# A change to a kernel

A Trainium2 kernel in raw Bass. Each change is traced through the code before it is run; then its result is given, and at the end why.

## The inputs

From the reference program:

~~~python
D_MODEL = 1024
BATCH = 1
SEQ = 512
DEPTH = 1
N_META = 16
D_MIX = 2 * D_MODEL
D_SSD = D_MIX // 2
SSD_HEAD_DIM = 64
SSD_HEADS = D_SSD // SSD_HEAD_DIM
SSD_GROUPS = 2
SSD_HEADS_PER_GROUP = SSD_HEADS // SSD_GROUPS
SSD_STATE = 128
SSD_CONV = 4
SSD_CHUNK = 256
D_XBC = D_SSD + 2 * SSD_GROUPS * SSD_STATE
D_S5 = D_MIX - D_SSD
S5_GROUP_WIDTH = 16
S5_GROUPS = D_S5 // S5_GROUP_WIDTH
S5_STATE = 64
D_FF = 4 * D_MODEL
D_IN_PROJ = D_SSD + D_XBC + SSD_HEADS + D_S5
NORM_EPS = 1e-5
DT_MIN = 0.001
DT_MAX = 0.1
_first_inputs = first_inputs
_narrow_inputs = first_inputs
DEPTH_2 = 2
CTX_LEN = 256
GRID_W = 64
CONV_DIM = 512
CONV_K = 31
NA_HEADS = 8
HEAD_DIM = 64
NA_DIM = NA_HEADS * HEAD_DIM
NA_KH_MAX = 8
NA_KW = 16
ROPE_THETA = 10000.0
FFN_DIM = 2816
FFN_CONV_K = 3
N_BRANCH = 2
EPS = 1e-6
GLU_END = 2 * CONV_DIM
QKV_END = GLU_END + 3 * NA_DIM
IN_DIM = QKV_END + N_BRANCH * D_MODEL
_drawn_inputs = setup_inputs
def setup_inputs(seed=0):
    out = dict(first_inputs(seed))
    for name, value in second_inputs(seed + 1).items():
        if name != "x":
            out[name + "_2"] = value
    return out
def setup_inputs(seed=0):
    import zlib
    import numpy as np
    out = dict(_drawn_inputs(seed))
    spreads = {}
    factors = {'lam_re': 6.675,
     'ctx_2': 2.748,
     'norm1_g_2': 8.0,
     'conv_dw_b_2': 8.0,
     'conv_ln_g_2': 8.0,
     'conv_ln_b_2': 8.0,
     'na_rpb_2': 8.0,
     'norm2_g_2': 6.392,
     'ffn_dw_b_2': 6.896,
     'final_norm_g_2': 2.837}
    for name, (base, spread) in spreads.items():
        noise = np.random.default_rng([zlib.crc32(name.encode()), seed]).standard_normal(out[name].shape)
        drawn = base * np.exp(spread * noise) if base else spread * noise
        out[name] = jnp.asarray(drawn.astype(out[name].dtype))
    for name, factor in factors.items():
        out[name] = (out[name] * factor).astype(out[name].dtype)
    return out
~~~

## The kernel

This version passes the check below. Parts that the changes do not touch are left out, as marked.

~~~python
import itertools
import math
import numpy as np
import concourse.bass as bass
import concourse.mybir as mybir
from concourse.alu_op_type import AluOpType as ALU
F32 = mybir.dt.float32
F32R = mybir.dt.float32r
ACT = mybir.ActivationFunctionType
AX = mybir.AxisListType
P = 128
DM = 1024
NT = DM // P
# ... lines 14 to 25 left out
NPAIR = S5_G // 2
# ... lines 27 to 34 left out
NH, DH = 8, 64
# ... lines 36 to 41 left out
R = 4
# ... lines 43 to 70 left out
CONST = {"ident": 0, "ones": 128, "ones512": 256, "tri": 384, "rot": 512, "cos": 640, "sin": 1152, "keep": 1664}
NCONST = 1664 + NCH * CHUNK
class Steps:
    def __init__(self, sem, names, first=0):
        self.sem, self.names, self.n = sem, names, len(names)
# ... lines 76 to 82 left out
    def past(self, step, i=0, back=0):
        return (i + (self.first + CREDIT - back)) * self.n + self.names.index(step) + 1
def build(nc, A, out, ud, yd, pd):
# ... lines 86 to 96 left out
    wraw = at("wraw", [P, R, 8, P], 0)
    whi = at("whi", [P, R, 8, P], 16 * K, F32R)
    wlo = at("wlo", [P, R, 8, P], 32 * K, F32R)
# ... lines 100 to 107 left out
    O_HH = O_X + 2 * XB
    O_HL = O_HH + 16 * K
    hhi = at("hhi", [P, NT, SEQ], O_HH, F32R)
    h1 = at("h1", [P, NT, SEQ], O_HH)
    hlo = at("hlo", [P, NT, SEQ], O_HL, F32R)
# ... lines 113 to 123 left out
    SC = O_KC + 8 * K
    ps = nc.alloc_psum_tensor("ps", [P, 8, 512], F32)
    ident = cst[:, CONST["ident"]:CONST["ident"] + P]
    ones = cst[:, CONST["ones"]:CONST["ones"] + P]
    ones512 = cst[:, CONST["ones512"]:CONST["ones512"] + P]
# ... lines 129 to 133 left out
    def col(name, k=0):
        return vec[:, bass.ds(VEC[name][0] + k, 1)]
    def colr(name, n, k=0):
        return vec[:, VEC[name][0] + k:VEC[name][0] + k + n]
# ... lines 138 to 140 left out
    unit_done = [sem(f"unit_done{s}") for s in range(R)]
    acc_free = [sem(f"acc_free{s}") for s in range(R)]
# ... lines 143 to 178 left out
    def split_hi(act, g, i=0, rb=0):
# ... lines 180 to 183 left out
        act.wait_ge(unit_done[s], rnd + 1)
        act.activation(whi[:, s], wraw[:, s], ACT.Copy).then_inc(hi_done[s], 1)
    def split_lo(pool, g, i=0, rb=0):
# ... lines 187 to 190 left out
        pool.tensor_tensor(wlo[:, s], wraw[:, s], whi[:, s].bitcast(F32), ALU.subtract).then_inc(lo_done[s], 1)
    def pool_units(pool, U, n, per=4):
# ... lines 193 to 196 left out
    def act_units(act, U, n, per=4):
        def body(i):
            for j in range(per):
                split_hi(act, U + j + R, i, per // R)
        loop(act, min(n, (N_UNITS - R - U) // per), body)
    def parts_of(s, T, wide):
        if not wide:
            return [(s, 0, T)]
        return [(2 * s, 0, T)] if T <= 512 else [(2 * s, 0, HALF), (2 * s + 1, HALF, TM)]
    def hi_split(pe, g, i, rb):
        pe.wait_ge(hi_done[slot(g, i, rb)[0]], split_round(g, i, rb) + 1)
    def lo_split(pe, g, i, rb):
# ... lines 209 to 215 stand in the diff
        def product(w, x, kt, start, stop):
            parts = [(s + R * (kt // 4), 0, T)] if dual else parts_of(s, T, wide)
            for bank, a, b in parts:
                last = pe.matmul(ps[:, bank, 0:b - a], w[:, s, kt], x[:, kt, c0 + a:c0 + b], start=start, stop=stop)
            if more:
                last = second(pe, s, w, more[x is xl], kt, start, stop)
# ... lines 222 to 231 stand in the diff
        for kt in range(nk):
            last = product(wlo, xh, kt, False, kt % 4 == 3 if dual else kt == nk - 1)
        last.then_inc(unit_done[s], 1)
    def second(pe, s, w, part, kt, start, stop):
        return pe.matmul(ps[:, R + s, 0:CTX], w[:, s, kt], part[:, kt], start=start, stop=stop)
    def pe_quad(pe, g, i, rb, xh, xl, T, nk=8, hi=None, lo=None, wide=False, c0=0, more=None, between=None, held=None, early=None):
        tail = nk - 2
        def product(j, w, x, kt, start=False, stop=False):
            s = slot(g + j, i, rb)[0]
            for bank, a, b in parts_of(s, T, wide):
                last = pe.matmul(ps[:, bank, 0:b - a], w[:, s, kt], x[:, kt, c0 + a:c0 + b], start=start, stop=stop)
            if more:
                last = second(pe, s, w, more[x is xl], kt, start, stop)
            return last
        if whole(g):
            for kt in range(tail):
                if hi is not None:
                    hi(pe, kt)
                for j in range(R):
# ... lines 251 to 253 left out
                    product(j, wraw, xh, kt, start=kt == 0)
            if between:
                between()
            for j in range(R):
                for kt in range(tail, nk):
                    if j == 0 and hi is not None:
                        hi(pe, kt)
                    last = product(j, wraw, xh, kt, stop=kt == nk - 1)
                last.then_inc(unit_done[slot(g + j, i, rb)[0]], 1)
# ... lines 263 to 266 left out
        for kt in range(tail):
# ... lines 268 to 272 left out
            for j in units:
                if kt == 0:
                    ready(j)
                product(j, whi, xh, kt, start=kt == 0)
            if lo is not None:
                lo(pe, kt)
            for j in units:
                product(j, whi, xl, kt)
            if kt:
                for j in units:
                    if kt == 1:
                        lo_split(pe, g + j, i, rb)
                    product(j, wlo, xh, kt - 1)
# ... lines 286 to 294 left out
        for j in range(R):
# ... lines 296 to 304 left out
            if slot(g + j)[0] != held:
                last.then_inc(unit_done[slot(g + j, i, rb)[0]], 1)
    def read_out(g, i=0, rb=0, back=0):
        return slot(g, i, rb)[1] + 2 - back
    def all_freed(eng, U):
        for s in range(R):
            eng.wait_ge(acc_free[s], (U - 1 - s) // R + 2 if U > s else 1)
# ... lines 312 to 341 left out
    def norm_act(act, n, T, eps, split=True, shift=None, dst=None, sums=6, one=False):
        norm_root_act(act, n, T, eps, sums)
        if T > 512:
            act.wait_ge(n_row.sem, n_row.past("row", n))
            act.activation(flat(nrs[:, 0:T], T), ps[:, 6:8, 0:HALF], ACT.Copy).then_inc(n_root.sem, 1)
# ... lines 347 to 349 left out
    def norm_root_act(act, n, T, eps, sums=6):
# ... lines 351 to 357 left out
    def norm_hi_act(act, n, kt, T, shift=None, dst=None, one=False):
        act.wait_ge(n_t.sem, n_t.past("t", t_before[n] + kt))
        b = shift(kt) if shift else 0.0
        act.activation((x1 if one else (dst or (xhi, xlo))[0])[:, kt, 0:T], ntt[:, kt % 2, 0:T], ACT.Identity, bias=b).then_inc(n_hi.sem, 1)
    def raw_hi_act(act, n, kt, src, g, dst):
        act.activation(dst[:, kt, 0:SEQ], src(kt), ACT.Copy, scale=g(kt)).then_inc(n_hi.sem, 1)
# ... lines 364 to 368 left out
    def raw_lo_dve(dve, n, kt, src, g, hi, lo):
        dve.wait_ge(n_hi.sem, n_hi.past("hi", hi_before[n] + kt))
        dve.scalar_tensor_tensor(lo[:, kt, 0:SEQ], src(kt), g(kt), hi[:, kt, 0:SEQ].bitcast(F32), ALU.mult, ALU.subtract).then_inc(n_lo.sem, 1)
# ... lines 372 to 374 left out
    def norm_sums_pe(pe, n, T, bank=6):
# ... lines 376 to 387 left out
    def norm_dve(dve, n, src, T, gain, split=True, shift=None, dst=None, one=False):
# ... lines 389 to 409 left out
        for kt in range(NT):
            dve.scalar_tensor_tensor(src(kt), src(kt), gain(kt), r, ALU.mult, ALU.mult).then_inc(n_fin.sem, 1)
        dve.drain()
    def norm_scale_dve(dve, n, src, T, gain, shift=None, dst=None, one=False, also=None):
# ... lines 414 to 420 left out
        for kt in range(NT):
# ... lines 422 to 425 left out
            if not one:
                b = shift(kt) if shift else 0.0
                dve.scalar_tensor_tensor(ylo[:, kt, 0:T], t(kt), b, yhi[:, kt, 0:T].bitcast(F32),
                                         ALU.add, ALU.subtract).then_inc(n_lo.sem, 1)
# ... lines 430 to 447 left out
                    lo=lambda pe, kt: pe.wait_ge(n_lo.sem, n_lo.past("lo", lo_before[NORM[name]] + kt)))
# ... lines 449 to 471 left out
        pe_quad(pe, U_U, 0, 0, xhi, xlo, TM, wide=True, **normed("mix"))
        loop_u(U_U + R, 1, TM)
        pe_unit(pe, U_DT, 0, 0, xhi, xlo, TM, wide=True)
        loop_u(U_XBC, 3, TM)
        loop_u(U_Z, 2, SEQ, N_META)
    def proj_act(act):
        for m in range(NT):
            s, rnd = slot(U_U + m)
            act.wait_ge(unit_done[s], rnd + 2)
            if m >= 2:
                act.wait_ge(s_uw[m % 2], 16 * (m // 2))
            act.activation(uk[:, m % 2].rearrange("p k (a c) -> p a c k", a=2),
                           ps[:, 2 * s:2 * s + 2, 0:HALF].rearrange("p a (c k) -> p a c k", k=LB), ACT.Copy).then_inc(acc_free[s], 1)
            split_hi(act, U_U + m + R)
            act.wait_ge(acc_free[s], read_out(U_U + m))
            act.dma_start(ud[m], uk[:, m % 2].rearrange("p k c -> p (k c)")).then_inc(s_uw[m % 2], 16)
        s, rnd = slot(U_DT)
        act.wait_ge(unit_done[s], rnd + 2)
        act.activation(flat(dtx[:, :], TM), ps[0:16, 2 * s:2 * s + 2, 0:HALF], ACT.Identity, bias=col("dtb")[0:16]).then_inc(acc_free[s], 1)
        act.activation(sp1[:, 0:1], col("alog")[0:16], ACT.Exp).then_inc(s_dta.sem, 1)
# ... lines 492 to 495 left out
        act.activation(dty[:, :], dty[:, :], ACT.Ln, bias=1.0).then_inc(s_dta.sem, 1)
# ... lines 497 to 500 left out
        for m in range(XBC_TILES):
            s, rnd = slot(U_XBC + m)
            act.wait_ge(unit_done[s], rnd + 2)
# ... lines 504 to 506 left out
            act.activation(flat(cac[:, m % 2], TM), acc(s, TM), ACT.Identity, scale=col("cw3", m), bias=col("cb", m)).then_inc(acc_free[s], 1)
# ... lines 508 to 511 left out
        def z_body(i):
            for j in range(4):
                s, rnd = slot(U_Z + j, i, 1)
                act.wait_ge(unit_done[s], rnd + 2)
# ... lines 516 to 518 left out
    def proj_dve(dve):
# ... lines 520 to 536 left out
        for m in range(XBC_TILES):
            j = m % 4
            dve.wait_ge(acc_free[(U_XBC + m) % R], read_out(U_XBC + m))
# ... lines 540 to 574 left out
    def ada_cols(act, a):
        act.wait_ge(f_c.sem, f_c.past("cols", a))
        cols = ps[:, turned_bank(a), 0:24].rearrange("p (j a c) -> p a j c", j=4, a=3)
        act.activation(mod[:, :].rearrange("p l m c -> p (l m c)")[:, 24 * a:24 * a + 24].rearrange("p (a j c) -> p a j c", a=3, j=4),
                       cols, ACT.Copy).then_inc(f_r.sem, 1)
# ... lines 580 to 677 left out
        for kt in range(NT):
# ... lines 679 to 725 left out
    def ssd_keep_act(act, c):
# ... lines 727 to 729 left out
        act.activation(btok[:, :], ps[:, 2, 0:256].rearrange("p (a b) -> p a b", a=2), ACT.Copy).then_inc(d_bt.sem, 1)
# ... lines 731 to 761 left out
        for kt in range(NT):
# ... lines 763 to 784 left out
    def ssd_clamp_dve(dve, c, q):
        dve.wait_ge(d_bc.sem, d_bc.past("bc", 4 * (c - 1) + q))
        dve.tensor_tensor(wd[:, c % 2, heads_of(q)], ps[:, 4 + q % 2].rearrange("p (h l) -> p h l", h=4),
                          adt[:, c, 0, heads_of(q)].unsqueeze(2).to_broadcast([P, 4, CHUNK]), ALU.min).then_inc(d_min.sem, 1)
# ... lines 789 to 794 left out
    def ssd_x_dve(dve, c):
        dve.wait_ge(d_xt.sem, d_xt.past("xt", c))
        last = dve.tensor_tensor(xdt[:, :], ps[:, 0:2].rearrange("p a (h d) -> p (a h) d", d=HEAD),
                                 adt[:, c, 1].unsqueeze(2).to_broadcast([P, 16, HEAD]), ALU.mult)
        if c:
            dve.wait_ge(d_tb.sem, d_tb.past("tb", c))
            dve.tensor_tensor(cbm[:, :], ps[:, 2, 256:512].rearrange("p (a b) -> p a b", a=2),
                              tri.unsqueeze(1).to_broadcast([P, 2, CHUNK]), ALU.mult).then_inc(d_cb.sem, 1)
# ... lines 803 to 817 left out
    def ssd_dve(dve):
# ... lines 819 to 827 left out
        for c in range(1, NCH):
# ... lines 829 to 841 left out
            for g in range(2):
                dve.wait_ge(d_w.sem, d_w.past("w", 2 * (c - 1) + g))
                w = wd[:, c % 2, group(g)]
                dve.tensor_tensor(w, w, cbm[:, g].unsqueeze(1).to_broadcast([P, 8, CHUNK]), ALU.mult).then_inc(d_wm.sem, 1)
# ... lines 846 to 855 left out
        for kt in range(NT):
            raw_lo_dve(dve, NORM["ssd"], kt, ysrc, g1("g_ssd"), hhi, hlo)
    ysrc = lambda kt: Y[:, kt]
    def add_pe(pe, U, n, xh, xl, T, nk=8, hi=None, lo=None, more=None):
        pe_quad(pe, U, 0, 0, xh, xl, T, nk, hi=hi, lo=lo, more=more)
        loop(pe, n - 1, lambda i: [pe_unit(pe, U + R + j, i, 1, xh, xl, T, nk, more=more) for j in range(4)])
    def add_unit_dve(dve, g, i, rb, m, dst, T, gate=None, other=None, r=None):
        s, rnd = slot(g, i, rb)
        dve.wait_ge(unit_done[s], rnd + 2)
# ... lines 865 to 876 left out
    def add_dve(dve, U, n, dst, T, gate=None, other=None):
        loop(dve, n, lambda i: [add_unit_dve(dve, U + j, i, 1, i * 4 + j, dst, T, gate, other) for j in range(4)])
        dve.drain()
    def add_norm_dve(dve, U, n, dst, T, gate=None):
# ... lines 881 to 885 left out
    def add_norm_act(act, U, n, src, T):
        added = lambda e, kt: e.wait_ge(acc_free[(U + kt) % R], read_out(U + kt))
# ... lines 888 to 967 left out
    def s5_sin_act(act):
        act.wait_ge(e_pv.sem, e_pv.past("angle"))
        act.activation(q(SN), q(RR), ACT.Sin)
        act.activation(q(CN), q(Q1), ACT.Sin, bias=col("halfpi"), scale=-1.0).then_inc(e_pa.sem, 1)
# ... lines 972 to 995 left out
    def s5_powers_dve(dve):
# ... lines 997 to 1023 left out
        wide = lambda x: x.unsqueeze(2).to_broadcast([P, NPAIR, 16])
# ... lines 1025 to 1056 left out
            eng.wait_ge(f_l.sem, f_l.past("lo", i - 2))
        eng.dma_start(yf[:, i % 2], yd[i % 2]).then_inc(s_yr[i], 16)
    def s5_tables(dve, i):
# ... lines 1060 to 1062 left out
        def product(o, n, x, w, neg):
            ta, tb, tc, td = (t[:, 0:4 * n * 16].rearrange("p (q k h) -> p q k h", q=4, k=n) for t in (t1, t2, t3, t4))
            xx = tuple(v.unsqueeze(2).to_broadcast([P, 4, n, 16]) for v in x)
            ww = tuple(v.rearrange("p k q -> p q k").unsqueeze(3).to_broadcast([P, 4, n, 16]) for v in w)
            dve.tensor_tensor(ta, xx[0], ww[0], ALU.mult)
            dve.tensor_tensor(tb, xx[1], ww[1], ALU.mult)
            dve.tensor_tensor(tc, xx[0], ww[1], ALU.mult)
            dve.tensor_tensor(td, xx[1], ww[0], ALU.mult)
            dve.drain()
            if neg:
                dve.wait_ge(f_y.sem, f_y.past("y", i, 2))
            dve.tensor_tensor(o[:, 0], ta, tb, ALU.subtract)
            if neg:
                ins = dve.scalar_tensor_tensor(o[:, 1].rearrange("p q k h -> p (q k h)"), tc.rearrange("p q k h -> p (q k h)"),
                                               -1.0, td.rearrange("p q k h -> p (q k h)"), ALU.mult, ALU.subtract)
            else:
                ins = dve.tensor_tensor(o[:, 1], tc, td, ALU.add)
            dve.drain()
            return ins
        product(ba, 8, (s5bar[:, 0, pr], s5bar[:, 1, pr]), (s5pwr[:, 0, :, pr], s5pwr[:, 1, :, pr]), False)
        product(b, 9, (cc5[:, 0, pr], cc5[:, 1, pr]), (s5pw[:, 0, :, pr], s5pw[:, 1, :, pr]), True).then_inc(f_tab.sem, 1)
# ... lines 1084 to 1116 left out
    def s5_lo(dve, i):
        dve.wait_ge(f_h.sem, f_h.past("hi", i))
        dve.tensor_tensor(hlo[:, i], yf[:, i % 2], hhi[:, i].bitcast(F32), ALU.subtract).then_inc(f_l.sem, 1)
# ... lines 1120 to 1179 left out
    def s5_pe(pe):
# ... lines 1181 to 1183 left out
        pe.wait_ge(acc_free[g % R], read_out(g))
# ... lines 1185 to 1188 left out
        for i in range(NT):
            a = ADA_SSD + ADA_HEAD + 8 * i
            more = lambda b, e: ada_pe(pe, a + b, a + e) if i + 1 < NT else None
# ... lines 1192 to 1209 left out
    def s5_bat_act(act, i):
        b = head_bank(i)
        act.wait_ge(f_hd.sem, f_hd.past("bat", i))
        act.activation(bat[:, :], ps[:, b:b + 2].rearrange("p r (q m) -> p r q m", q=4), ACT.Copy).then_inc(f_a.sem, 1)
# ... lines 1214 to 1227 left out
    def s5_hi(act, i):
        act.wait_ge(s_yr[i], 16)
        act.activation(hhi[:, i], yf[:, i % 2], ACT.Copy).then_inc(f_h.sem, 1)
# ... lines 1231 to 1266 left out
    def glu_act(act):
        act.wait_ge(f_l.sem, f_l.past("lo", NT - 1))
        n = NORM["s5"]
        out_done = lambda e, kt: e.wait_ge(acc_free[(U_GLU + 2 * kt) % R], read_out(U_GLU + 2 * kt))
        src = lambda kt: s5o[:, kt]
        for m in range(NT):
# ... lines 1273 to 1275 left out
            act.wait_ge(unit_done[s], rnd + 2)
            act.wait_ge(acc_free[g % R], read_out(g, 0, 0, 1))
            act.activation(sgl[:, m % 2], ps[:, s, :], ACT.Sigmoid, bias=col("b_glu", m + 8)).then_inc(acc_free[s], 1)
# ... lines 1279 to 1287 left out
    def glu_dve(dve):
        n, src = NORM["s5"], lambda kt: s5o[:, kt]
        for m in range(NT):
            g = U_GLU + 2 * m
            s, rnd = slot(g)
            dve.wait_ge(unit_done[s], rnd + 2)
            dve.wait_ge(acc_free[(g + 1) % R], read_out(g + 1))
# ... lines 1295 to 1304 left out
    def out2_act(act):
        n = NORM["mlp"]
        added = lambda e, kt: e.wait_ge(acc_free[(U_OUT2 + kt) % R], read_out(U_OUT2 + kt))
# ... lines 1308 to 1312 left out
        act.wait_ge(unit_done[s], rnd + 2)
        for kt in range(NT):
# ... lines 1315 to 1326 left out
        for kt in range(NT):
# ... lines 1328 to 1330 left out
    def raw_pe(pe, U, n, xh, xl, sums, late=None):
        pe_quad(pe, U, 0, 0, xh, xl, SEQ, early=sums, between=lambda: norm_rows_pe(pe, NORM[n], SEQ), **normed(n))
# ... lines 1333 to 1344 left out
    m_v, m_h, m_l = steps("mlp_square", "v"), steps("mlp_hi", "hi"), steps("mlp_lo", "lo")
    rv = at("rv", [P, 2, SEQ], SC + 4 * K)
    def mlp_pe(pe):
        n = NORM["mlp"]
        def chunk(c, b, last=False):
# ... lines 1350 to 1355 left out
            pe_quad(pe, U_FF + 16 * b + 8, c, 4, hhi, hlo, SEQ, hi=lambda pe, kt: pe.wait_ge(m_h.sem, m_h.past("hi", c * 8 + (8 * b + kt))),
                    lo=lambda pe, kt: pe.wait_ge(m_l.sem, m_l.past("lo", c * 8 + (8 * b + kt))))
# ... lines 1358 to 1364 left out
    def mlp_act(act, context):
        act.dma_start(resc[:, :], A["ctxT"]).then_inc(s_c, 16)
        first = NORM["c0a"]
        def chunk(c):
            for m in range(8):
                act.wait_ge(acc_free[(U_FF + m) % R], read_out(U_FF + m, c, 4))
                act.wait_ge(m_l.sem, m_l.past("lo", c * 8 + m, 2))
                act.activation(rv[:, m % 2], rl[:, m % 2], ACT.Square).then_inc(m_v.sem, 1)
                split_hi(act, U_FF + m + R, c, 4)
                act.wait_ge(m_v.sem, m_v.past("v", c * 8 + m))
                act.activation(hhi[:, m], rv[:, m % 2], ACT.Copy).then_inc(m_h.sem, 1)
# ... lines 1376 to 1385 left out
        for kt in range(NT):
            norm_hi_act(act, first, kt, CTX, context.modv(0), one=True)
        for m in range(NT):
            norm_square(act, NORM["final1"], m, lambda kt: res[:, kt], SEQ,
                        lambda e, kt: e.wait_ge(acc_free[(N_B1 - 8 + kt) % R], read_out(N_B1 - 8 + kt)))
        norm_root_act(act, NORM["final1"], SEQ, "eps5")
    def mlp_dve(dve, context):
        first = NORM["c0a"]
        r = raw_row_dve(dve, NORM["mlp"])
        def scaled(c, m):
            s, rnd = slot(U_FF + m, c, 4)
            dve.wait_ge(unit_done[s], rnd + 2)
            dve.wait_ge(m_v.sem, m_v.past("v", c * 8 + m, 2))
            dve.scalar_tensor_tensor(rl[:, m % 2], ps[:, s, :], 0.0, r, ALU.max, ALU.mult).then_inc(acc_free[s], 1)
        def chunk(c):
            scaled(c, 0)
            for m in range(8):
                if m + 1 < 8:
                    scaled(c, m + 1)
                dve.wait_ge(m_h.sem, m_h.past("hi", c * 8 + m))
                dve.tensor_tensor(hlo[:, m], rv[:, m % 2], hhi[:, m].bitcast(F32), ALU.subtract).then_inc(m_l.sem, 1)
# ... lines 1407 to 1419 left out
        norm_scale_dve(dve, first, context.src, CTX, context.gain(0), context.modv(0), one=True)
# ... lines 1421 to 1436 left out
    lst = at("lst", [P, 2, 4], SC + 48 * K + 832)
    ub = at("ub", [P, 4, SEQ + 2 * PADT], SC + 32 * K)
    co = at("co", [P, 4, SEQ], O_HL)
    cn = at("cn", [P, 4, SEQ], SC + 32 * K)
    gs = at("gs", [P, 2, SEQ], O_HH + 8 * K)
    mhi = at("mhi", [P, NT, SEQ], SC, F32R)
    m1 = at("m1", [P, NT, SEQ], SC)
    mlo = at("mlo", [P, NT, SEQ], SC + 16 * K, F32R)
    gt = at("gt", [P, 2 * NT, SEQ], SC)
    mv = at("mv", [P, 2, SEQ], SC + 40 * K)
# ... lines 1447 to 1457 left out
    lsq = at("lsq", [P, 4, SEQ], SC + 40 * K)
    lmu = at("lmu", [P, SEQ], O_HH)
# ... lines 1460 to 1514 left out
    def context_values_pe(pe, p):
        for j in range(4):
            pe.wait_ge(acc_free[(p.U + 4 + j) % R], read_out(p.U + 4 + j))
# ... lines 1518 to 1521 left out
    def kv_act(act, p, then):
        n = then.norm(0)
        for kt in range(NT):
            norm_square(act, n, kt, then.src, then.T, SUMS[then.key + "a"])
        norm_root_act(act, n, then.T, "eps6")
        for j in range(4):
            s, rnd = slot(p.U + j)
            act.wait_ge(unit_done[s], rnd + 2)
            act.activation(kctx[:, j], ps[:, s, 0:p.T], ACT.Copy).then_inc(acc_free[s], 1)
            split_hi(act, p.U + j + R)
        for j in range(4):
            g = p.U + 4 + j
            s, rnd = slot(g)
            act.wait_ge(unit_done[s], rnd + 2)
            act.activation(gv[:, j], ps[:, s, 0:p.T], ACT.Copy).then_inc(acc_free[s], 1)
# ... lines 1537 to 1541 left out
        for kt in range(NT):
# ... lines 1543 to 1564 left out
    def pe_filler(pe, p, g):
# ... lines 1566 to 1568 left out
        pe.wait_ge(acc_free[(g - 2) % R], read_out(g - 2))
        o = ps[:, s % 2, 0:p.T]
        if p.one:
            for kt in range(NT):
                last = pe.matmul(o, wraw[:, s, kt], x1[:, kt, 0:p.T], start=kt == 0, stop=kt == NT - 1)
            last.then_inc(unit_done[s], 1)
            return
        for kt in range(NT):
# ... lines 1577 to 1579 left out
        for kt in range(NT):
            last = pe.matmul(o, wlo[:, s, kt], xhi[:, kt, 0:p.T], start=False, stop=kt == NT - 1)
        last.then_inc(unit_done[s], 1)
    def pe_post(pe, p, g):
# ... lines 1584 to 1587 left out
        pe.wait_ge(acc_free[g % R], read_out(g))
# ... lines 1589 to 1595 left out
    def keys_ready(pe, p, h):
        if p.lat:
            pe.wait_ge(p.x_v.sem, p.x_v.past("done", 3 * h + 1))
        else:
            for g in (p.U + 8 + 3 * h, p.U + 9 + 3 * h):
                pe.wait_ge(acc_free[g % R], read_out(g))
# ... lines 1602 to 1626 left out
    def values_pe(pe, p, n):
# ... lines 1628 to 1630 left out
        if j == 0:
            pe.wait_ge(p.x_v.sem, p.x_v.past("done", 3 * hp + 2 if p.lat else hp))
            if hp and p.one:
                pe.wait_ge(p.o_a.sem, p.o_a.past("hi", hp - 1))
            elif hp:
                pe.wait_ge(p.o_v.sem, p.o_v.past("lo", hp - 1))
# ... lines 1637 to 1645 left out
    def whole_of(p, x):
        return {id(xhi): x1, id(hhi): h1, id(mhi): m1}[id(x)] if p.one else x
    def mix_pe(pe, p):
        xh = whole_of(p, xhi)
        if p.one:
            pe_quad(pe, p.U, 0, 0, xh, xlo, p.T, between=lambda: norm_sums_pe(pe, NORM["final1"], SEQ), **normed(p.key + "a"))
            norm_rows_pe(pe, NORM["final1"], SEQ)
        elif p.l == 0:
            normed(p.key + "a")["hi"](pe, NT - 1)
            normed(p.key + "a")["lo"](pe, NT - 1)
            for j in range(R):
                pe_unit(pe, p.U + j, 0, 0, xh, xlo, p.T)
        else:
            pe_quad(pe, p.U, 0, 0, xh, xlo, p.T, **normed(p.key + "a"))
        for j in range(4):
            pe_unit(pe, p.U + R + j, 0, 0, xh, xlo, p.T)
# ... lines 1662 to 1664 left out
        for g in range(p.U + 8, p.U + 8 + PRE):
            if g < p.U + 10:
                all_freed(pe, g)
# ... lines 1668 to 1678 left out
            for g in fillers(p, n) if n < p.N else [p.U + 28 + n - p.N]:
                pe_filler(pe, p, g)
                if held:
                    pe_post(pe, p, held)
                held = g
        all_freed(pe, p.U + 30)
        if p.one:
            pe.wait_ge(p.o_a.sem, p.o_a.past("hi", 3))
        else:
# ... lines 1688 to 1694 stand in the diff
        a = ps[:, s % 2 if g < p.U + 30 else s, 0:p.T]
        act.wait_ge(unit_done[s], rnd + 2)
        if k == "gate":
            if h % 4 == 0:
                act.wait_ge(p.a_pv.sem, p.a_pv.past("values", h // 4 * p.nj + p.nj - 1))
            act.activation(gt[:, h, 0:p.T], a, ACT.Sigmoid).then_inc(acc_free[s], 1)
        elif k == "v":
            if h:
                act.wait_ge(p.x_v.sem, p.x_v.past("done", 3 * h - 1 if p.lat else h - 1))
            act.activation(bycol(vraw[:, 0:p.T]) if p.lat else vraw[:, 0:p.T], grid(a) if p.lat else a, ACT.Copy).then_inc(acc_free[s], 1)
        elif p.lat:
# ... lines 1706 to 1708 left out
            act.activation(raw[:, i], a, ACT.Copy, scale=DH ** -0.5 if k == "q" else 1.0).then_inc(acc_free[s], 1)
        else:
            o = heads[h][0][:, 0:p.T] if k == "q" else kctx[:, h]
            act.activation(o, a, ACT.Copy, scale=DH ** -0.5 if k == "q" else 1.0).then_inc(acc_free[s], 1)
        split_hi(act, g + R)
    def copied_act(act, p, n):
        act.wait_ge(p.a_turn.sem, p.a_turn.past("turned", n))
        act.wait_ge(p.a_pv.sem, p.a_pv.past("values", n, 1))
        act.activation(pT[:, :, 0:p.W], ps[:, 6:8, 0:p.W], ACT.Copy).then_inc(p.a_pt.sem, 1)
    def exps_act(act, p, n):
# ... lines 1719 to 1723 left out
        for h in range(2):
            c = 2 * (n % 2) + h
            ins = act.activation(pex[:, h, 0:p.W], ps[:, 4 + h, 0:p.W], ACT.Exp, bias=sm[:, 0, c:c + 1], accum_out=sm[:, 1, c:c + 1])
        ins.then_inc(p.a_exp.sem, 1)
    def scale_act(act, p, n):
        c = 2 * (n % 2)
        act.wait_ge(p.a_rec.sem, p.a_rec.past("rec", n))
        for h in range(2):
            x = pex[:, h, 0:p.W]
            ins = act.activation(x, x, ACT.Copy, scale=sm[:, 2, c + h:c + h + 1])
        ins.then_inc(p.a_sc.sem, 1)
    def out_hi_act(act, p, hp):
        src, o = ps[:, 2, 0:p.T], whole_of(p, hhi)[:, 4 + hp, 0:p.T]
        act.wait_ge(p.a_pv.sem, p.a_pv.past("values", hp * p.nj + p.nj - 1))
        act.activation(grid(o) if p.lat else o, bycol(src) if p.lat else src, ACT.Copy).then_inc(p.o_a.sem, 1)
# ... lines 1739 to 1741 left out
    def mix_act(act, p):
        T = p.T
        for m in range(4):
# ... lines 1745 to 1747 left out
            act.wait_ge(unit_done[s], rnd + 2)
            act.wait_ge(acc_free[g % R], read_out(g, 0, 0, 1))
# ... lines 1750 to 1754 left out
        act.wait_ge(acc_free[(p.U + 6) % R], read_out(p.U + 6))
# ... lines 1756 to 1769 left out
                now = [p.U + 28 + n - p.N]
            if out_due(p, n) is not None:
                out_hi_act(act, p, out_due(p, n))
            for g in now[:-1]:
                evac_act(act, p, g)
            late = now[-1:]
        for g in range(p.U + 29, p.U + 36):
            evac_act(act, p, g)
        for m in range(4):
# ... lines 1779 to 1785 stand in the diff
                act.activation(h1[:, m, 0:T], lsq[:, m, 0:T], ACT.Silu, bias=colr(f"lnb{p.l}", 1, m)).then_inc(p.c_h.sem, 1)
                continue
            act.activation(cn[:, m, 0:T], lsq[:, m, 0:T], ACT.Silu, bias=colr(f"lnb{p.l}", 1, m))
            act.drain()
            act.activation(hhi[:, m, 0:T], cn[:, m, 0:T], ACT.Copy).then_inc(p.c_h.sem, 1)
    def post_dve(dve, p, i):
        h, k = divmod(i, 3) if p.lat else (i, 2)
        qT, kT, vT = heads[h]
        dve.wait_ge(p.x_p.sem, p.x_p.past("post", i))
# ... lines 1795 to 1837 left out
    def out_lo_dve(dve, p, hp):
        src, o, h = ps[:, 2, 0:p.T], hlo[:, 4 + hp, 0:p.T], hhi[:, 4 + hp, 0:p.T].bitcast(F32)
# ... lines 1840 to 1842 left out
        dve.tensor_tensor(o, src, h, ALU.subtract).then_inc(p.o_v.sem, 1)
    def conv_taps(dve, p, ks, tiles=(2, 3)):
        for k in ks:
            for m in tiles:
                o = co[:, m, 0:p.T]
                dve.scalar_tensor_tensor(o, ub[:, m, k:k + p.T], colr(f"dw{p.l}", 1, k * 4 + m), o, ALU.mult, ALU.add)
            dve.drain()
    def mix_dve(dve, p):
        T, l = p.T, p.l
        dve.memset(ub[:, :, 0:PADT], 0.0)
        dve.memset(ub[:, :, PADT + T:2 * PADT + T], 0.0)
        for m in range(4):
            g = p.U + 2 * m
            s, rnd = slot(g)
            dve.wait_ge(unit_done[s], rnd + 2)
            dve.wait_ge(acc_free[(g + 1) % R], read_out(g + 1))
# ... lines 1859 to 1862 left out
        if p.one:
            norm_in_place_dve(dve, NORM["final1"], rsrc, SEQ, g1("g_final"))
        for m in (2, 3):
            dve.tensor_scalar(co[:, m, 0:T], ub[:, m, 0:T], colr(f"dw{l}", 1, m), colr(f"dwb{l}", 1, m), ALU.mult, ALU.add)
# ... lines 1867 to 1874 left out
        for n in range(p.N + 2):
# ... lines 1876 to 1880 left out
            if out_due(p, n) is not None and not p.one:
# ... lines 1882 to 1884 left out
        some(KTAP)
        dve.wait_ge(p.a_pv.sem, p.a_pv.past("values", p.N - 1))
        dve.wait_ge(p.c_g.sem, p.c_g.past("conv", p.taps - 2))
        conv_taps(dve, p, range(p.taps, KTAP), (0, 1))
        a = lmu[:, 0:T]
        dve.tensor_tensor(a, co[:, 0, 0:T], co[:, 1, 0:T], ALU.add)
        for m in (2, 3):
            dve.drain()
            ins = dve.tensor_tensor(a, a, co[:, m, 0:T], ALU.add)
# ... lines 1894 to 1900 stand in the diff
            dve.drain()
            dve.wait_ge(p.c_a.sem, p.c_a.past(f"sq{m}"))
            ins = dve.tensor_tensor(a, a, lsq[:, m, 0:T], ALU.add)
        ins.then_inc(p.c_v.sem, 1)
        dve.wait_ge(p.c_a.sem, p.c_a.past("root"))
# ... lines 1906 to 1927 stand in the diff
        for g in range(p.U, p.U + 8):
            split_lo(pool, g + R)
        pool.wait_ge(acc_free[(p.U + 6) % R], read_out(p.U + 6))
        for m in range(2):
            pool.tensor_scalar(co[:, m, 0:T], ub[:, m, 0:T], colr(f"dw{l}", 1, m), colr(f"dwb{l}", 1, m), ALU.mult, ALU.add)
        for k in range(1, p.taps):
            if p.U + 11 + k < p.U + 40:
                split_lo(pool, p.U + 11 + k)
            for m in range(2):
                o = co[:, m, 0:T]
                pool.drain()
                pool.tensor_tensor(ct[:, 0:T], ub[:, m, k:k + T], colr(f"dw{l}", 1, k * 4 + m).to_broadcast([P, T]), ALU.mult)
                pool.drain()
                ins = pool.tensor_tensor(o, o, ct[:, 0:T], ALU.add)
            ins.then_inc(p.c_g.sem, 1)
        pool.drain()
        for g in range(p.U + 11 + p.taps, p.U + 40):
# ... lines 1945 to 1957 stand in the diff
                    product(g, wraw, hh, kt, start=kt == 4, stop=kt == 7)
                return
            hi_split(pe, g, 0, 0)
# ... lines 1961 to 1996 stand in the diff
                norm_square(act, then.norm(0), kt, then.src, then.T, lambda e, kt: e.wait_ge(n_fin.sem, n_fin.past("fin", NT - 1)))
            return
        split_hi(act, p.U + 36 + R)
        for m in range(NT):
# ... lines 2001 to 2026 stand in the diff
            lo(NT - 1)
    def ffn_units(p):
        U = p.U + 52
        for t0, n in CHUNKS2:
            yield U, U + 2 * n, t0, n
            U += 2 * n + 8
    def ffn_pe(pe, p, q):
        for U, D, t0, n in ffn_units(p):
            up = U if t0 else U + R
            more = (xchi, xclo) if q else None
            if not t0 and q:
                pe_quad(pe, U, 0, 0, xhi, xlo, p.T, held=3, **normed(p.key + "b"))
                first_context_pe(pe, U, q, 3).then_inc(unit_done[3], 1)
            elif not t0:
                pe_quad(pe, U, 0, 0, xhi, xlo, p.T, **normed(p.key + "b"))
            loop(pe, (D - up) // R, lambda i: [pe_unit(pe, up + j, i, 1, xhi, xlo, p.T, more=more) for j in range(4)])
            ready = dict(hi=lambda pe, kt: pe.wait_ge(p.f_h.sem, p.f_h.past("hi", t0 + kt)),
                         lo=lambda pe, kt: pe.wait_ge(p.f_v.sem, p.f_v.past("lo", t0 + kt)))
            if q:
                add_pe(pe, D, 2, h2hi, h2lo, p.T, n, more=(h2hi[:, :, SEQ:], h2lo[:, :, SEQ:]), **ready)
            else:
                add_pe(pe, D, 2, hhi, hlo, p.T, n, **ready)
    def first_context_pe(pe, U, q, s):
# ... lines 2050 to 2056 left out
        for kt in range(NT):
            second(pe, s, whi, xchi, kt, kt == 0, False)
            second(pe, s, wlo, xchi, kt, False, False)
            last = second(pe, s, whi, xclo, kt, False, kt == NT - 1)
        return last
    def out_latent_pe(pe, p, q):
        pe_quad(pe, p.U + 44, 0, 0, mhi, mlo, p.T, hi=lambda pe, kt: pe.wait_ge(p.m_h.sem, p.m_h.past("hi", kt)),
                lo=lambda pe, kt: pe.wait_ge(p.m_l.sem, p.m_l.past("lo", kt)))
        norm_sums_pe(pe, q.norm(1), q.T)
        for j in range(R):
            pe_unit(pe, p.U + 48 + j, 0, 0, mhi, mlo, p.T)
            if j == 0:
                norm_rows_pe(pe, q.norm(1), q.T)
        U = p.U + 52
# ... lines 2071 to 2076 left out
    def out_latent_act(act, p, q):
        for kt in range(NT):
            norm_square(act, q.norm(1), kt, q.src, q.T, SUMS["c0b"])
        norm_root_act(act, q.norm(1), q.T, "eps6")
        for m in range(R):
            split_hi(act, p.U + 44 + m + R)
        for kt in range(NT):
            norm_hi_act(act, q.norm(1), kt, q.T, q.modv(3), (xchi, xclo))
        added = lambda e, kt: e.wait_ge(acc_free[(p.U + 44 + kt) % R], read_out(p.U + 44 + kt))
# ... lines 2086 to 2091 left out
        for kt in range(NT):
# ... lines 2093 to 2103 left out
    def ffn_act(act, p, q):
        T, l = p.T, p.l
        W = T + CTX if q else T
        f, gated, h = (f2, g2, h2hi) if q else (fa, fs[:, :, 1], hhi)
        for U, D, t0, n in ffn_units(p):
            def hi(m):
                act.wait_ge(p.f_v.sem, p.f_v.past("h", t0 + m))
                act.activation(h[:, m, 0:W], gated[:, m % 2, 0:W], ACT.Copy).then_inc(p.f_h.sem, 1)
            for m in range(n):
                t, j = t0 + m, m % 2
                for k, name in enumerate("ag"):
                    g = U + 2 * m + k
                    s, rnd = slot(g)
                    act.wait_ge(unit_done[s], rnd + 2)
# ... lines 2118 to 2125 left out
                act.wait_ge(acc_free[(U + 2 * m + 1) % R], read_out(U + 2 * m + 1))
# ... lines 2127 to 2135 left out
    def ffn_dve(dve, p, q):
        T, l = p.T, p.l
        W = T + CTX if q else T
        f, gated, h, hl = (f2, g2, h2hi, h2lo) if q else (fa, fs[:, :, 1], hhi, hlo)
        for U, D, t0, n in ffn_units(p):
            def gate(m):
# ... lines 2142 to 2147 left out
                dve.tensor_tensor(hl[:, m, 0:W], gated[:, j, 0:W], h[:, m, 0:W].bitcast(F32), ALU.subtract).then_inc(p.f_v.sem, 1)
# ... lines 2149 to 2174 left out
    SUMS = {"c0b": lambda e, kt: e.wait_ge(acc_free[(N_B1 + N_WHOLE - 8 + kt) % R], read_out(N_B1 + N_WHOLE - 8 + kt)),
            "c1a": lambda e, kt: e.wait_ge(acc_free[(U_KV - 8 + kt) % R], read_out(U_KV - 8 + kt)),
            "l1a": lambda e, kt: e.wait_ge(acc_free[(U_KV - 8 + kt) % R], read_out(U_KV - 8 + kt))}
# ... lines 2178 to 2180 left out
        for kt in range(NT):
# ... lines 2182 to 2187 left out
        add = lambda m: add_unit_dve(dve, p.U + 44 + m, 0, 0, m, p.res, p.T, p.modv(2))
        for m in range(R):
            add(m)
        norm_scale_dve(dve, n, then.src, then.T, then.gain(0), then.modv(0), also=lambda kt: add(R + kt // 2) if kt % 2 else None)
# ... lines 2192 to 2206 left out
    with nc.Block() as setup:
        @setup.gpsimd
        def _(pool):
            for s in every_steps:
                s.credit(pool)
            for s in range(R):
                pool.nop().then_inc(unit_done[s], 1)
                pool.nop().then_inc(acc_free[s], 1)
    with nc.Block() as block:
        @block.sync
        def _(sp):
# ... lines 2218 to 2220 left out
            def load(g, row, i=0, rb=0):
                s = g % R
                if whole(g - R):
                    sp.wait_ge(unit_done[s], slot(g, i, rb)[1] + 1)
                elif g >= R:
                    sp.wait_ge(lo_done[s], freed_round(g, i, rb))
                sp.dma_start(wraw[:, s], A["stream"][row]).then_inc(landed[s], 16)
# ... lines 2228 to 2240 left out
            def unit_worked(sp, g):
                s, rnd = slot(g)
                sp.wait_ge(unit_done[s], rnd + 2)
            def load_ada(u):
                s, rnd = ada_slot(u)
                if u < ADA_RAW:
                    sp.wait_ge(lo_done[s], rnd)
                    sp.dma_start(wraw[:, s], A["w_ada"][u]).then_inc(landed[s], 16)
# ... lines 2249 to 2258 left out
            sp.wait_ge(n_lo.sem, n_lo.past("lo", 2 * NT - 1))
# ... lines 2260 to 2292 left out
        def _(pe):
# ... lines 2294 to 2300 left out
            add_pe(pe, U_GLU, 4, hhi, hlo, SEQ, hi=lambda pe, kt: pe.wait_ge(f_h.sem, f_h.past("hi", kt)),
                   lo=lambda pe, kt: pe.wait_ge(f_l.sem, f_l.past("lo", kt)))
            raw_pe(pe, U_OUT2, "s5", xhi, xlo, lambda: norm_sums_pe(pe, NORM["s5"], SEQ))
            mlp_pe(pe)
            for p in passes:
# ... lines 2306 to 2311 left out
                if p.one:
                    pe_quad(pe, p.U + 44, 0, 0, m1, mlo, p.T, hi=lambda pe, kt: pe.wait_ge(p.m_w.sem, p.m_w.past("w", kt)))
# ... lines 2314 to 2319 left out
                else:
                    add_pe(pe, p.U + 44, 2, mhi, mlo, p.T, hi=lambda pe, kt: pe.wait_ge(p.m_h.sem, p.m_h.past("hi", kt)),
                           lo=lambda pe, kt: pe.wait_ge(p.m_l.sem, p.m_l.past("lo", kt)))
# ... lines 2323 to 2326 left out
        def _(act):
# ... lines 2328 to 2337 left out
            act.activation(cs[:, :], colr("c", 16).rearrange("p (k c) -> p k c", c=2), ACT.Silu).then_inc(s_cs, 1)
# ... lines 2339 to 2435 left out
def consts():
# ... lines 2437 to 2449 left out
    half = DH // 2
# ... lines 2451 to 2465 left out
def unit_stream(a):
# ... lines 2467 to 2493 left out
    for l in range(2):
# ... lines 2495 to 2501 left out
        co, na = tiles(a["w_conv_out_2"][l]), tiles(a["w_na_out_2"][l])
# ... lines 2503 to 2552 left out
    for m, (lo, hi) in MIX.items():
# ... lines 2554 to 2594 left out
~~~

## The check

Each version is built for the chip and then run in the instruction-level simulator with its race detector on. The run must end, and the outputs must be finite and agree with the reference within bounds. A version can fail by a data race, a semaphore race, a deadlock, NaN or inf, wrong values, a read of memory that it has not written, or a refusal by the build. The simulator fills memory that was never written with NaN and refuses most reads of bytes that still belong to an earlier tile. The race detector takes semaphore waits and drains, with what follows from them, as order. Queue order serves between TensorE's matmuls and transposes, except in the row-tile case below; on another engine it does not order a compute instruction's write after an earlier compute instruction's read, whatever the distance. It also counts as data races, when nothing orders them, two engines on one PSUM bank and 32-partition quadrant, reads included; two matmuls from different row tiles of one tiling mode into one bank and quadrant; and two Pool instructions in which different Q7 cores both read or both write the same 16 partitions, the cores being counted from each operand's start partition. A wait on an engine's compute instruction covers its earlier compute instructions. Most reads of SBUF or PSUM bytes last written under another tensor's name are refused, padding included.

## Change 1, to the kernel above

~~~diff
--- before.py
+++ after.py
@@ -209,7 +209,7 @@
         pe.wait_ge(lo_done[slot(g, i, rb)[0]], freed_round(g, i, rb) + 1)
     def here(pe, g, i, rb):
         pe.wait_ge(landed[slot(g, i, rb)[0]], (raw_round(g, i, rb) + 1) * 16)
-    def pe_unit(pe, g, i, rb, xh, xl, T, nk=8, dual=False, wide=False, c0=0, more=None):
+    def pe_unit(pe, g, i, rb, xh, xl, T, nk=8, dual=False, wide=False, c0=0, more=None, half=None):
         s, rnd = slot(g, i, rb)
         (here if whole(g) else hi_split)(pe, g, i, rb)
         pe.wait_ge(acc_free[s], rnd + 1)
@@ -222,10 +222,14 @@
             return last
         if whole(g):
             for kt in range(nk):
+                if half and kt == 4:
+                    half()
                 last = product(wraw, xh, kt, kt % 4 == 0 if dual else kt == 0, kt % 4 == 3 if dual else kt == nk - 1)
             last.then_inc(unit_done[s], 1)
             return
         for kt in range(nk):
+            if half and kt == 4:
+                half()
             product(whi, xh, kt, kt % 4 == 0 if dual else kt == 0, False)
             product(whi, xl, kt, False, False)
         lo_split(pe, g, i, rb)
@@ -1688,7 +1692,6 @@
             pe.wait_ge(p.o_v.sem, p.o_v.past("lo", 3))
         for g in range(p.U + 30, p.U + 36):
             pe_unit(pe, g, 0, 0, xh, xlo, p.T)
-        conv_mean_pe(pe, p)
     def evac_act(act, p, g):
         s, rnd = slot(g)
         k, h = kind(p, g)
@@ -1779,7 +1782,7 @@
             act.wait_ge(p.c_v.sem, p.c_v.past(f"cen{m}"))
             act.activation(lsq[:, m, 0:T], cn[:, m, 0:T], ACT.Square).then_inc(p.c_a.sem, 1)
         act.wait_ge(p.c_p.sem, p.c_p.past("var"))
-        act.activation(lst[:, 0, 0:T // P], ps[:, 7, 0:T // P], ACT.Sqrt, bias=col("eps6")).then_inc(p.c_a.sem, 1)
+        act.activation(lst[:, 0, 0:T // P], ps[:, p.U % R, 0:T // P], ACT.Sqrt, bias=col("eps6")).then_inc(p.c_a.sem, 1)
         for m in range(4):
             act.wait_ge(p.c_n.sem, p.c_n.past("n", m))
             if p.one:
@@ -1894,7 +1897,7 @@
         ins.then_inc(p.c_v.sem, 1)
         dve.wait_ge(p.c_p.sem, p.c_p.past("mu"))
         for m in range(4):
-            dve.tensor_tensor(cn[:, m, 0:T], co[:, m, 0:T], ps[:, 7, 0:T], ALU.subtract).then_inc(p.c_v.sem, 1)
+            dve.tensor_tensor(cn[:, m, 0:T], co[:, m, 0:T], ps[:, p.U % R, 0:T], ALU.subtract).then_inc(p.c_v.sem, 1)
         dve.wait_ge(p.c_a.sem, p.c_a.past("sq1"))
         dve.tensor_tensor(a, lsq[:, 0, 0:T], lsq[:, 1, 0:T], ALU.add)
         for m in (2, 3):
@@ -1906,22 +1909,22 @@
         dve.reciprocal(lst[:, 1, 0:T // P], lst[:, 0, 0:T // P]).then_inc(p.c_r.sem, 1)
         dve.wait_ge(p.c_p.sem, p.c_p.past("row"))
         for m in range(4):
-            dve.scalar_tensor_tensor(lsq[:, m, 0:T], cn[:, m, 0:T], colr(f"lng{l}", 1, m), ps[:, 7, 0:T], ALU.mult, ALU.mult).then_inc(p.c_n.sem, 1)
+            dve.scalar_tensor_tensor(lsq[:, m, 0:T], cn[:, m, 0:T], colr(f"lng{l}", 1, m), ps[:, p.U % R, 0:T], ALU.mult, ALU.mult).then_inc(p.c_n.sem, 1)
         for m in range(0 if p.one else 4):
             dve.wait_ge(p.c_h.sem, p.c_h.past("hi", m))
             dve.tensor_tensor(hlo[:, m, 0:T], cn[:, m, 0:T], hhi[:, m, 0:T].bitcast(F32), ALU.subtract).then_inc(p.c_lo.sem, 1)
     def conv_mean_pe(pe, p):
         pe.wait_ge(p.c_v.sem, p.c_v.past("acc"))
-        pe.matmul(ps[:, 7, 0:p.T], ones512, lmu[:, 0:p.T], start=True, stop=True).then_inc(p.c_p.sem, 1)
+        pe.matmul(ps[:, p.U % R, 0:p.T], ones512, lmu[:, 0:p.T], start=True, stop=True).then_inc(p.c_p.sem, 1)
     def conv_var_pe(pe, p):
         pe.wait_ge(p.c_v.sem, p.c_v.past("t"))
         for j in range(p.T // P):
-            last = pe.matmul(ps[:, 7, j:j + 1], lmu[:, j * P:(j + 1) * P], ones512[:, 0:1], start=True, stop=True)
+            last = pe.matmul(ps[:, p.U % R, j:j + 1], lmu[:, j * P:(j + 1) * P], ones512[:, 0:1], start=True, stop=True)
         last.then_inc(p.c_p.sem, 1)
     def conv_row_pe(pe, p):
         pe.wait_ge(p.c_r.sem, p.c_r.past("rec"))
         for j in range(p.T // P):
-            last = pe.matmul(ps[:, 7, j * P:(j + 1) * P], lst[:, 1, j:j + 1].to_broadcast([P, P]), ident, start=True, stop=True)
+            last = pe.matmul(ps[:, p.U % R, j * P:(j + 1) * P], lst[:, 1, j:j + 1].to_broadcast([P, P]), ident, start=True, stop=True)
         last.then_inc(p.c_p.sem, 1)
     def mix_pool(pool, p):
         T, l = p.T, p.l
@@ -1945,13 +1948,11 @@
             split_lo(pool, g)
     def merge_pe(pe, p):
         M = p.U + 36
-        all_freed(pe, M)
-        pe.wait_ge(p.c_v.sem, p.c_v.past("cen3"))
+        hh = whole_of(p, hhi)
         def product(g, w, x, kt, start=False, stop=False):
             s = g % R
             return pe.matmul(ps[:, s + R * (kt // 4), 0:p.T], w[:, s, kt], x[:, kt, 0:p.T], start=start, stop=stop)
-        hh = whole_of(p, hhi)
-        def attention_part(g):
+        def attention_hi(g):
             if p.one:
                 here(pe, g, 0, 0)
                 for kt in range(4, 8):
@@ -1961,36 +1962,71 @@
             for kt in range(4, 8):
                 product(g, whi, hhi, kt, start=kt == 4)
                 product(g, whi, hlo, kt)
+        def attention_lo(g):
+            if p.one:
+                return
             lo_split(pe, g, 0, 0)
             for kt in range(4, 8):
                 product(g, wlo, hhi, kt, stop=kt == 7)
-        attention_part(M)
-        attention_part(M + 1)
+        attention_hi(M)
+        pe.wait_ge(acc_free[M % R], read_out(M - R))
+        conv_mean_pe(pe, p)
+        attention_lo(M)
+        attention_hi(M + 1)
+        attention_lo(M + 1)
+        attention_hi(M + 2)
+        attention_lo(M + 2)
         conv_var_pe(pe, p)
+        attention_hi(M + 3)
         conv_row_pe(pe, p)
-        pe.wait_ge(p.c_n.sem, p.c_n.past("n", 3))
-        attention_part(M + 2)
-        attention_part(M + 3)
+        attention_lo(M + 3)
+        def hi_part(j, kt):
+            if p.one:
+                return product(M + j, wraw, hh, kt, start=kt == 0, stop=kt == 3)
+            product(M + j, whi, hhi, kt, start=kt == 0)
+            return product(M + j, wlo, hhi, kt)
+        def lo_part(j, kt):
+            return product(M + j, whi, hlo, kt, stop=kt == 3)
+        def counted(j, last):
+            last.then_inc(unit_done[(M + j) % R], 1)
+        all_freed(pe, M)
         for kt in range(4):
             pe.wait_ge(p.c_h.sem, p.c_h.past("hi", kt))
+            for j in range(1, R):
+                last = hi_part(j, kt)
+                if p.one and kt == 3:
+                    counted(j, last)
+            if kt == 2:
+                pe.wait_ge(p.c_n.sem, p.c_n.past("n", 3))
+                hi_part(0, 0)
+                hi_part(0, 1)
+            if kt >= 2:
+                last = hi_part(0, kt)
+                if p.one and kt == 3:
+                    counted(0, last)
+            if kt and not p.one:
+                pe.wait_ge(p.c_lo.sem, p.c_lo.past("lo", kt - 1))
+                for j in range(1, R):
+                    lo_part(j, kt - 1)
+        if not p.one:
+            pe.wait_ge(p.c_lo.sem, p.c_lo.past("lo", 3))
+            for kt in range(4):
+                last = lo_part(0, kt)
+            counted(0, last)
+            for j in range(1, R):
+                counted(j, lo_part(j, 3))
+        def summed(m):
             if p.one:
-                for j in range(R):
-                    last = product(M + j, wraw, hh, kt, start=kt == 0, stop=kt == 3)
-                    if kt == 3:
-                        last.then_inc(unit_done[(M + j) % R], 1)
-                continue
-            for j in range(R):
-                product(M + j, whi, hhi, kt, start=kt == 0)
-                product(M + j, wlo, hhi, kt)
-            pe.wait_ge(p.c_lo.sem, p.c_lo.past("lo", kt))
-            for j in range(R):
-                last = product(M + j, whi, hlo, kt, stop=kt == 3)
-                if kt == 3:
-                    last.then_inc(unit_done[(M + j) % R], 1)
+                pe.wait_ge(p.m_w.sem, p.m_w.past("w", m))
+            else:
+                pe.wait_ge(p.m_v.sem, p.m_v.past("v", m))
         for j in range(4):
-            pe_unit(pe, M + R + j, 0, 0, hh, hlo, p.T, dual=True)
+            pe_unit(pe, M + R + j, 0, 0, hh, hlo, p.T, dual=True, half=lambda: summed(j))
         if p.one:
+            summed(R + 2)
             norm_sums_pe(pe, NORM["l0a"], SEQ)
+    def merged(p, m):
+        return mv[:, m % 2, 0:p.T] if m < R else ps[:, R + m % R, 0:p.T]
     def merge_act(act, p, then=None):
         if p.one:
             for kt in range(NT):
@@ -2001,26 +2037,26 @@
             if m + 1 < NT:
                 split_hi(act, p.U + 37 + m + R)
             act.wait_ge(p.m_v.sem, p.m_v.past("v", m))
-            act.activation(mhi[:, m, 0:p.T], mv[:, m % 2, 0:p.T], ACT.Copy).then_inc(p.m_h.sem, 1)
+            act.activation(mhi[:, m, 0:p.T], merged(p, m), ACT.Copy).then_inc(p.m_h.sem, 1)
     def merge_dve(dve, p, then=None):
         T = p.T
         all_freed(dve, p.U + 36)
         def lo(m):
             dve.wait_ge(p.m_h.sem, p.m_h.past("hi", m))
-            dve.tensor_tensor(mlo[:, m, 0:T], mv[:, m % 2, 0:T], mhi[:, m, 0:T].bitcast(F32), ALU.subtract).then_inc(p.m_l.sem, 1)
+            dve.tensor_tensor(mlo[:, m, 0:T], merged(p, m), mhi[:, m, 0:T].bitcast(F32), ALU.subtract).then_inc(p.m_l.sem, 1)
         for m in range(NT):
             s, rnd = slot(p.U + 36 + m)
             if p.one:
                 norm_add(dve, then.norm(0), m, then.T)
             dve.wait_ge(unit_done[s], rnd + 2)
-            gc, ga = gt[:, m, 0:T], gt[:, m + NT, 0:T]
-            dve.tensor_tensor(gc, ps[:, s, 0:T], gc, ALU.mult)
-            dve.tensor_tensor(ga, ps[:, s + R, 0:T], ga, ALU.mult).then_inc(acc_free[s], 1)
+            gc, ga = gt[:, m, 0:T], ps[:, s + R, 0:T]
+            dve.tensor_tensor(gc, ps[:, s, 0:T], gc, ALU.mult).then_inc(acc_free[s], 1)
+            dve.tensor_tensor(ga, ga, gt[:, m + NT, 0:T], ALU.mult)
             dve.drain()
             if p.one:
-                dve.tensor_tensor(m1[:, m, 0:T], gc, ga, ALU.add).then_inc(p.m_w.sem, 1)
+                dve.tensor_tensor(m1[:, m, 0:T], ga, gc, ALU.add).then_inc(p.m_w.sem, 1)
                 continue
-            dve.tensor_tensor(mv[:, m % 2, 0:T], gc, ga, ALU.add).then_inc(p.m_v.sem, 1)
+            dve.tensor_tensor(merged(p, m), ga, gc, ALU.add).then_inc(p.m_v.sem, 1)
             if m:
                 lo(m - 1)
         if not p.one:
~~~

### Trace

1. Hunks in order.
 - `pe_unit`: new `half` callback, run before kt 4 on both paths.
 - `mix_pe`: `conv_mean_pe` removed from the end.
 - ACT root, DVE centring, DVE scaling, and the PE mean, var and row matmuls: bank 7 becomes bank `p.U % R`.
 - `merge_pe`: attention split into hi and lo parts, with the statistics interleaved. The `cen3` wait is dropped, `all_freed` moves later, and unit 0's conv half is delayed. Units M+4..M+7 gain `half`, and `one` gains `summed(R + 2)`.
 - `merged`: `mv` for m<4, PSUM bank 4+m%4 for m>=4. ACT and DVE use it.
 - `merge_dve`: `acc_free` moves to the first multiply. The attention product stays in PSUM bank s+4.

2. Banks in `merge_pe`. M = p.U+36, so M%4 = p.U%4; call it s0. Conv halves use banks 0..3 and attention halves use 4..7 (`s + R * (kt // 4)`). The statistics bank is s0, the conv bank of unit M and previously the output of unit M-4 = U+32. Is U+32 still being read when the mean is written? `pe.wait_ge(acc_free[M % R], read_out(M - R))` precedes `conv_mean_pe`. With s0 = 0 its value is M/4-1+2, the same as `all_freed` gives: (M-1)//4+2. Closed.

3. Mean, var and row share bank s0.
 - The mean is read by DVE in four centrings. The var matmuls wait for "t", which is counted on `c_v` after the cen steps, so all reads of the mean are over and the removed `cen3` wait is implied.
 - ACT reads var and gives "root"; DVE waits for root and gives "rec"; PE waits for rec before the row.
 - DVE reads the row four times. PE waits for `c_n` "n" 3 before `hi_part(0, 0)`, the next write to s0. Units 1..3 write other banks meanwhile.
 - `lmu` is rewritten by DVE only after "mu", and `hhi[:, 0]`, which covers its bytes, only after n 0, hence after row and var. Closed.

4. Attention halves now start before `all_freed(pe, M)`. Who last read banks 4..7? Printed readers in the mix are `exps_act` (4, 5) and `copied_act` (6, 7). Before U+30 PE waits for `o_a` "hi" 3 or `o_v` "lo" 3. These follow the last values products, which need the pT copy and therefore the exps. Units U+30..35 use `parts_of` banks 0..3. The operands `hhi[4..7]` and `hlo[4..7]` are covered by the same waits. The weights are waited for by `here`, `hi_split` and `lo_split`. The synchronisation inside `values_pe` is left out in part, but its order relative to the `o_` waits does not change.

5. Conv halves of M..M+3. `all_freed(pe, M)` stands before the loop, so the banks of j=1..3 are read out.
 - kt=0: j=1..3 hi and wlo products, start at kt 0.
 - kt=1: the same, then "lo" 0 and `lo_part(j, 0)`.
 - kt=2: n 3, then j=0 gets kt 0, 1, 2, its start on kt 0.
 - kt=3: all j; lo for kt 2.
 - Afterwards "lo" 3: j=0 gets kt 0..3 and its count, and j=1..3 get `lo_part(j, 3)` and their counts.
 Each unit has all three products for four kt and one increment. For `one`, each unit is counted at kt 3. Every open group has its own bank.

6. Deadlock around statistics. PE needs hi splits of M..M+3 before var; ACT issues them in `evac_act` of U+32..U+35, before the conv squares. Pool's printed last loop reaches U+39 = M+3 without waiting for statistics. DVE's n steps need only the row. No cycle.

7. DVE merge operands. `tensor_tensor(gc, ps[:, s], gc)` has one PSUM input. `tensor_tensor(ga, ga, gt[m+8])` has one PSUM input and an fp32 PSUM output, legal for VectorE. The add takes `ga` (PSUM) and `gc` (SBUF), after a drain. `lo` takes a PSUM value and `mhi` from SBUF. In-place elementwise access is the exact same pattern. The Trainium skill's PSUM page allows at most one tensor input from PSUM; every instruction keeps that.

8. `acc_free[s]` now comes before bank s+4 is finished. Does unit M+4+j overwrite it? kt 0..3 go to bank j; then `half` waits for `m_v` "v" j (or `m_w` "w" j) before kt 4. The increment is on the add, the last reader of bank 4+j. For m<4 `merged` is in `mv`, so ACT and `lo` do not read the bank. Meanwhile DVE works in bank s+4 and PE in bank s: different banks. Closed. The `wlo` products come later still.

9. m>=4: the merged value stays in bank 4+m%4, read by ACT and then by DVE `lo`. ACT waits for v m, and DVE waits for "hi" m, so the two do not read together; `lo(m-1)` touches a different bank from ACT's m. Next PE writes: U+44 units use banks 0..3. In `out_latent_pe` `norm_sums_pe` (bank 6) follows a `pe_quad` whose `lo` callback waits for `m_l` up to kt 7. The tail of `pe_quad` is left out, but it must wait for `mlo[7]` before using it.

10. `one` pass: `norm_sums_pe` writes bank 6 (the default) right after M+7. `m=6` uses bank 6, and `summed(R + 2)` waits for w 6. Bank 7 is not named there; 512 columns fit one bank. The later row matmuls need a DVE reciprocal; where DVE issues it is left out. The T>512 form alone is shown using 6:8.

11. Deadlock in the second half. PE M+4+j waits for v j. DVE reaches v 3 after `lo(1)`, needing `m_h` 1. ACT at m=1 has split U+42, after unit_done of M+2, already counted. At m=2 it splits U+43 = M+7 after M+3. At m=3 it splits U+44 after M+4, which needs only v 0. For example PE M+7 needs the m=2 split and v 3, both available without M+7. No cycle. In `one`, DVE's `norm_add` depends on ACT squares, which wait for the finished norm.

12. SBUF aliases. `mhi[m]` covers `gt[m]`: ACT writes it after v m, whose add read `gc`. `mlo[m]` covers `gt[m+8]`: read by the second multiply and followed by a drain, with `lo(m)` later. `m1[m]` covers `gt[m]`: written by the add that reads it. `mv[m%2]`: at m=2 its reader `lo(0)` ran in iteration 1, and a drain of iteration 2 intervenes; ACT's read is behind "hi" 0. Drains order DVE write-after-read. No new name is read before it is written.

13. Semaphore counts. `acc_free` gets one increment per unit, and DVE starts after `all_freed(dve, p.U + 36)`, so ACT's and DVE's increments do not mix. `unit_done` stays on PE alone.

14. No fault was found. The riskiest new access is PE's write to bank 4+j in units M+4..M+7 after the earlier `acc_free`; it is closed by `half=lambda: summed(j)`. Next is the reuse of bank s0, closed by `c_n` "n" 3. Omitted lines around norm rows and the `pe_quad` tail leave a small risk. The forecast is a pass.

Verdict before the run: it passes the check (chance of passing: 85 in 100).

### Result

The version failed with a data race.

~~~text
PsumBankConflict: PSUM bank conflict (core 0): PE WRITE(ps) and the earlier Activation READ(ps) both use PSUM bank 4, partitions 0-31, and nothing orders them: the earlier instruction is Activation instruction #1003 and engine PE is only synchronized with Activation instructions through #998.
Prior Instruction I-15565 : ACT Activation wait:S[merge_v]>=9 out=[dt.float32r@mhi_155_set+2048:[[4096, 128], [1, 512]]] in=[dt.float32@ps_set+2048:[[4096, 128], [1, 512]], 0, 1, 0] func=ActivationFunctionType.Copy  update:S[merge_h]++1
Current Instruction I-7822 :  PE Matmult wait:S[merge_v]>=8 out=[dt.float32@ps_set+2048:[[4096, 128], [1, 512]]] in=[dt.float32r@hhi_58_set+2048:[[4096, 128], [1, 512]], dt.float32r@whi_50_set+512:[[4096, 128], [1, 128]]] start_tensor_calc=True stop_tensor_calc=False tile_size=(128, 128) tile_position=(0, 0) 
~~~

## Trying a fix

The Activation read, on `merge_v` >= 9, fills `mhi` +2048, so m is 4; its `ps` +2048 is bank 4. PE waits for `merge_v` >= 8, which is v 3, so it runs unit M+7, and `whi` +512 is slot 0, kt 4. Hence M+7 has slot 0 and `p.U % R` is 1. Unit M+4 then accumulates in banks 1 and 5, but the change's line `ps[:, R + m % R, 0:p.T]` puts its sum in bank 4, the attention bank of M+3 and M+7. `half` waits only for v 3, and v 4 comes later. Steps 8 and 9 took M % R as zero. The fix keeps the sum in its own unit's bank; a longer wait would still leave it sharing one with M+7. `summed(R + 2)` carries the same slip for bank 6.

~~~diff
--- before.py
+++ after.py
@@ -2024,8 +2024,8 @@
             pe_unit(pe, M + R + j, 0, 0, hh, hlo, p.T, dual=True, half=lambda: summed(j))
         if p.one:
-            summed(R + 2)
+            summed(R + (2 - p.U - 36) % R)
             norm_sums_pe(pe, NORM["l0a"], SEQ)
     def merged(p, m):
-        return mv[:, m % 2, 0:p.T] if m < R else ps[:, R + m % R, 0:p.T]
+        return mv[:, m % 2, 0:p.T] if m < R else ps[:, R + (p.U + 36 + m) % R, 0:p.T]
     def merge_act(act, p, then=None):
         if p.one:
~~~

Sums 4 to 7 now overwrite the attention products they come from. Unit M+4+j is the last merge unit on its bank, and its `half` wait covers the earlier sum there, so no merge matmul follows a late sum. `norm_sums_pe` waits for the one sum whose add reads bank 6. No count or space changes. What remains is a later writer of banks 4 to 7 in left-out lines, or a fault in the moved statistics that this race hid. Chance of passing: 84 in 100.

The patched version passed the check.

The pass bears out the `merged` line: each late sum now stays in its own unit's bank, which cures the race and gives up nothing; the patched version was not run on a chip. The `summed` line was not tested alone. "the one sum whose add reads bank 6" is wrong: two adds read it, m = 1 and 5 at residue 1, and the wait is for the later. At residue 1 that wait drops from w 6 to w 5.

## Why change 1 failed

Two engines may not use one PSUM bank and quadrant with nothing ordering them. The check states this rule, and the Trainium skill's PSUM page gives it for the chip, with measured errors and wrong data. Before the change the sums went to `mv` in SBUF, and `acc_free` followed the last read of both banks. A chip would be harmed (not run): tile 4 could be overwritten, or M+7's sum disturbed.

The trace in hindsight. Step 9 failed: "the merged value stays in bank 4+m%4 ... Next PE writes: U+44 units use banks 0..3". It took tile m's bank to be its own unit's and skipped M+5 to M+7, which PE issues after M+4. Step 2 named s0 but tried only s0 = 0. Step 8's "bank j" and "bank 4+j", the latter repeated in step 14, are also false: the banks are (p.U+j)%4 and 4+(p.U+j)%4. The argument survives for the add of unit M+j, since M+j and M+4+j share a slot. It does not cover a later sum parked in that bank, so step 14's "it is closed by `half=lambda: summed(j)`" is false for M+7: v 3 comes before sum 4 is written and read in bank 4.

Comparing `merged` with `ga = ... ps[:, s + R, 0:T]` would have shown two different indexings, and the diff itself writes `p.U % R`. The lone `pe_unit(pe, U_DT, ...)` between groups of four or more hints that later unit numbers need not be multiples of four. Putting s0 = 1 into both formulas exposes the clash.

Step 10's "`m=6` uses bank 6" likewise holds only for residue 0. The wait for w 6 covers the bank's last unit for residues 0, 1 and 2, not 3. The patched version computes the index from `p.U`, which gives the bank's last unit for every residue.

Step 7's "In-place elementwise access is the exact same pattern" does not hold for the add at m >= 4 in the failing pass: `ga` is in bank s+4, while `merged` names another bank. Step 6's "PE needs hi splits of M..M+3 before var" is false too: `conv_var_pe` comes before `attention_hi(M + 3)`, so var needs only those of M..M+2. Its conclusion of no cycle does not depend on that.

To carry over. When a value is parked in a PSUM bank chosen by a local index while the matmuls choose theirs by global unit number modulo R, work out both for a non-zero base residue. Then check every matmul still to come against the parked bank, including those of later units in the same phase.
